# A change to a kernel

A Trainium2 kernel in raw Bass. Each change is traced through the code before it is run; then its result is given, and at the end why.

## The inputs

From the reference program:

~~~python
D_MODEL = 1024
BATCH = 1
SEQ = 1024
DEPTH = 1
CHUNK = 64
PLE_DIM = 256
HEAD_DIM = 64
SWA_HEADS = 8
SWA_KV_HEADS = 2
SWA_GROUP = SWA_HEADS // SWA_KV_HEADS
WINDOW = 128
SWA_BLOCK = WINDOW
FOX_HEADS = 8
FOX_BLOCK = 128
D_FF = 4 * D_MODEL
N_BRANCH = 2
RMS_EPS = 1e-6
SWA_Q = SWA_HEADS * HEAD_DIM
SWA_KV = SWA_KV_HEADS * HEAD_DIM
FOX_W = FOX_HEADS * HEAD_DIM
GATE_W = N_BRANCH * D_MODEL
SPLIT_POINTS = tuple(np.cumsum([SWA_Q, SWA_KV, SWA_KV, FOX_W, FOX_W, FOX_W, FOX_HEADS]).tolist())
D_IN = SPLIT_POINTS[-1] + GATE_W
N_MIXERS = 2
N_POOL_LAYERS = (DEPTH + N_MIXERS - 1) // N_MIXERS
N_GLA_LAYERS = DEPTH // N_MIXERS
POOL_WIDTH = D_MODEL
POOL_WINDOWS = (2, 4, 8, 16)
POOL_GROUPS = len(POOL_WINDOWS)
POOL_GROUP_DIM = POOL_WIDTH // POOL_GROUPS
GLA_HEADS = 4
GLA_KEY_WIDTH = D_MODEL // 2
GLA_VALUE_WIDTH = D_MODEL
GLA_HEAD_K = GLA_KEY_WIDTH // GLA_HEADS
GLA_HEAD_V = GLA_VALUE_WIDTH // GLA_HEADS
GLA_GATE_RANK = 16
GLA_GATE_NORMALIZER = 16.0
def setup_inputs(seed=0):
    out = dict(first_inputs(seed))
    for name, value in second_inputs(seed + 1).items():
        if name != "x":
            out[name + "_2"] = value
    return out
def setup_inputs(seed=0):
    import zlib
    import numpy as np
    out = dict(_drawn_inputs(seed))
    spreads = {}
    factors = {'g_mix': 7.282,
     'swa_sinks': 8.0,
     'g_mlp': 3.03,
     'g_ple': 8.0,
     'norm_w_2': 4.33,
     'pool_group_b_2': 5.348,
     'final_norm_w_2': 2.831}
    for name, (base, spread) in spreads.items():
        noise = np.random.default_rng([zlib.crc32(name.encode()), seed]).standard_normal(out[name].shape)
        drawn = base * np.exp(spread * noise) if base else spread * noise
        out[name] = __import__('jax').numpy.asarray(drawn.astype(out[name].dtype))
    for name, factor in factors.items():
        out[name] = (out[name] * factor).astype(out[name].dtype)
    return out
~~~

## The kernel

This version passes the check below. Parts that the changes do not touch are left out, as marked.

~~~python
from contextlib import ExitStack
import numpy as np
import concourse.bass as bass
from concourse import mybir
F32 = mybir.dt.float32
F32R = mybir.dt.float32r
ALU = mybir.AluOpType
ACT = mybir.ActivationFunctionType
P = 128
D = 1024
NT = 8
EPS = 1e-6
FAR = 1e38
K = 1024
# ... lines 15 to 20 left out
    def of(self, *key):
        return self.sem, self.place[key]
    def up(self, *key):
        assert self.keys[self.n] == key, (self.keys[self.n], key)
        self.n += 1
        return self.sem, self.step
    def all(self):
        return self.sem, self.end
# ... lines 29 to 31 left out
    def wait_ge(self, sem, n):
        if self.met.get(id(sem), 0) < n:
            self.met[id(sem)] = n
            self.eng.wait_ge(sem, n)
def build(nc, A, out):
    ctx = ExitStack()
    with ctx:
        def new_sem(name):
            return ctx.enter_context(nc.semaphore(name))
        def signal(name, keys):
            return Signal(new_sem(name), keys)
        def follows(prior, keys):
            return Signal(prior.sem, keys, prior.step, prior.end)
        def landing(name, keys):
            return Signal(new_sem(name), keys, 16)
# ... lines 47 to 49 left out
        def at(name, off, shape, dt=F32):
            n = int(np.prod(shape[1:])) * 4
            assert off + n <= SIZE, (name, off, n)
            return nc.alloc_sbuf_tensor_at(name, list(shape), dt, offset=ARENA0 + off)
# ... lines 54 to 61 left out
        GB = at("GB", o, [P, D])
        o += 4096
        OH = o
        H = at("H", OH, [P, NT, D])
        OU = OH + 32 * K
        UH = at("UH", OU, [P, NT, D], F32R)
        UL = at("UL", OU + 32 * K, [P, NT, D], F32R)
        OX = OU + 64 * K
# ... lines 70 to 73 left out
        PS = ctx.enter_context(nc.psum_tensor("PS", [P, 8, 512], F32))
        def bank(b, n=512):
            return PS[:, b, 0:n]
# ... lines 77 to 84 left out
        out_v = out.rearrange("b (t p) d -> p (b t) d", p=P)
# ... lines 86 to 92 left out
        w_pi, w_gr, w_po = mat("pool_in_w_2"), mat("pool_group_w_2"), mat("pool_out_w_2")
# ... lines 94 to 102 left out
        qa_d, qb_d, kb_d = (scratch(n, [4, 2, P, D]) for n in ("qa", "qb", "kb"))
# ... lines 104 to 122 left out
            def at(self, k, c0, c1):
                (r, s), a = ring(self.load_of(k)), (k % self.per) * self.width
                return RH[r][:, s, a + c0:a + c1], RL[r][:, s, a + c0:a + c1]
        def slab512(w, r0, c0, nk=8):
            idx = []
            for j in range(nk // 2):
                src = w[r0 + 256 * j:r0 + 256 * j + 256, c0:c0 + 512].rearrange("(k p) c -> p k c", p=P)
                idx.append(load([(lambda s: s.rearrange("p (k c) -> p k c", k=2), src)], 1024))
            return Slab(idx, 2, 512)
# ... lines 132 to 151 left out
        S_qb = slab512(w_in, 0, 768)
        S_kb = slab512(w_in, 0, 1280)
        S_vb = slab512(w_in, 0, 1792)
        S_y = [(slab512(w_fx, 0, 512 * j, 4), slab512(w_sa, 0, 512 * j, 4)) for j in range(2)]
        S_mx = [slab512(w_mix, 0, 512 * j) for j in range(2)]
# ... lines 157 to 163 stand in the diff
        w_high, w_low = signal("w_high", [(i,) for i in range(NL)]), signal("w_low", [(i,) for i in range(NL)])
        w_used = new_sem("w_used")
        used = {}
        ts = range(NT)
        consts_in, gain_in = landing("consts_in", [("c",)]), landing("gain_in", [(n,) for n in ("mix", "mlp", "ple", "final", "out")])
        gain2_in = landing("gain2_in", [("pool",)])
        small_in = landing("small_in", [(n,) for n in ("inv", "bf", "snk", "pgb", "psc")])
        x_in = [landing(f"x_in{t}", [(n,) for n in ("norm", "mix", "h2_out", "h2_in")]) for t in ts]
        late_first = [4, 5, 6, 7, 0, 1, 2, 3]
# ... lines 173 to 179 stand in the diff
        normed = signal("normed", [(s, t) for s in orders for t in orders[s]])
        turned, u_high = signal("turned", turns), signal("u_high", turns)
        u_low = signal("u_low", [v for v in turns if v[0] != "mlp"])
        def turned_before(s, t):
# ... lines 184 to 189 left out
        XT = [at(f"XT{i}", OX + 4096 * i, [P, D]) for i in ts]
        XM = [at(f"XM{i}", 8 * K + 4096 * i, [P, D]) for i in range(2)]
        XS = [at(f"XS{i}", OX + 48 * K + 4096 * i, [P, D]) for i in range(2)]
# ... lines 193 to 196 left out
        spill_sum, spill_high, spill_low = signal("spill_sum", spills), signal("spill_high", spills), signal("spill_low", spills)
# ... lines 198 to 206 left out
        each = [(t,) for t in ts]
# ... lines 208 to 218 left out
        QS = at("QS", OH, [P, 4, D], F32R)
        BIAS = at("BIAS", OX + 48 * K, [P, 8, 256])
        T = [at(f"T{i}", OH + (16 + 4 * i) * K, [P, D]) for i in range(2)]
        PRH, PRL = (at(f"PR{n}", OH + (24 + 4 * i) * K, [P, 2, 512], F32R) for i, n in enumerate("HL"))
        OA = [at("OA0", OX + 24 * K, [P, 2, D]), at("OA1", OX + 40 * K, [P, 2, D])]
# ... lines 224 to 230 stand in the diff
        w_end = [len(w_tiles[i]) - 1 for i in wins]
        def window_events():
            found = []
            for i in wins:
                at_ = 10 + 5.55 * i + 3 * (i // NT)
# ... lines 236 to 244 left out
        SWA = window_events()
# ... lines 246 to 258 left out
        w_biased = signal("w_biased", [(i, r, x) for i, r in of_kind(SWA, "bias") for x in range(2)])
        w_topped, w_shifted, w_sunk = (signal(n, of_kind(SWA, "maximum")) for n in ("w_topped", "w_shifted", "w_sunk"))
        w_sinked = signal("w_sinked", [(i,) for i, r in of_kind(SWA, "probs") if r == 0])
        w_expd = signal("w_expd", [(i, a) for i, r in of_kind(SWA, "probs") for a in (2 * r, 2 * r + 1)])
        w_summed, w_inverted = (signal(n, of_kind(SWA, "inverse")) for n in ("w_summed", "w_inverted"))
        w_normed = signal("w_normed", of_kind(SWA, "norm"))
        w_turned, w_phigh, w_plow = (signal(n, of_kind(SWA, "turn")) for n in ("w_turned", "w_phigh", "w_plow"))
# ... lines 266 to 268 left out
        def quarter(name, off, j, k, dt=F32):
            return at(name, off, [P, 8, 1024], dt)[:, 4 * j:4 * j + 4, 512 * k:512 * k + 512]
        def block(name, off, dt=F32):
            return at(name, off, [P, 4, 512], dt)[:, :, :]
# ... lines 273 to 315 left out
        VB = at("VB", OH, [P, 8, NT, P], F32R)
# ... lines 317 to 321 left out
        PFH, PFL = (at(f"PF{n}", OU + 40 * K + 8 * K * i, [P, 4, 512], F32R) for i, n in enumerate("HL"))
# ... lines 323 to 409 left out
        by_token = [(c, t) for c in range(2) for t in ts]
        mix_sum, mix_added = signal("mix_sum", by_token), signal("mix_added", by_token)
        class Kind:
            def __init__(self, p, bank, fresh):
                self.p, self.bank, self.fresh = p, bank, fresh
# ... lines 415 to 457 left out
        wb_in = [follows(spill_out[i], [(u,) for u in units]) for i in range(4)]
        wf_sum_first = follows(f_topped, [(0, v[0]) for v in first_sums])
        wf_sum = follows(o_low_end, [(u, v[0]) for u in range(1, 8) for v in sums_of(u)])
        all_steps = [(n,) for n in range(n_steps)]
        wf_high, wf_low = follows(f_expd, all_steps), follows(f_biased, all_steps)
        WH = [block(f"WH{i}", (32 * K, 40 * K)[i], F32R) for i in range(2)]
        made = [(n,) for n in range(n_steps) if not loaded(n)]
        af_high, af_low = follows(f_high, made), follows(f_inverted, made)
# ... lines 466 to 476 left out
        hid_sum = follows(tok_sum, [(u, v) for u in range(1, 8, 2) for v in ("S1", "S3", "S2", "S4")])
# ... lines 478 to 489 left out
        st_sum = follows(f_scored, [(n, s) for n in range(n_steps) for s in range(4)])
# ... lines 491 to 495 left out
        ff_into_h = follows(y_first, into_h_keys)
# ... lines 497 to 504 left out
        quarters = [(j, hf) for j in range(2) for hf in range(2)]
# ... lines 506 to 512 left out
        YH = [at(f"YH{i}", (OH, 0)[i], [P, 4, D], F32R) for i in range(2)]
        YL = [at(f"YL{i}", (OH, 0)[i] + 16 * K, [P, 4, D], F32R) for i in range(2)]
        YF = [at(f"YF{i}", (OH, 0)[i] + 16 * K, [P, 4, D]) for i in range(2)]
        PLH, PLL = (at(f"PL{n}", 32 * K + 8 * K * i, [P, 2, D], F32R) for i, n in enumerate("HL"))
        WN = [at(f"WN{i}", OX + 48 * K + 4160 * i, [P, 1040]) for i in range(2)]
        tiles = [(g, j) for g in range(4) for j in range(2)]
        po_first = [(0, 0), (1, 0), (0, 1), (1, 1)]
# ... lines 520 to 537 stand in the diff
            return pl_added.of(*pl_keys[n]) if n < 8 else pl_added_end.of(n - 8)
        u_bank = {}
        for t in ts:
            after = (t, t + 1) if t <= 4 else ((4, 5), (6, 7), (4, 5))[t - 5]
# ... lines 542 to 547 left out
        def tensor(pe):
# ... lines 549 to 551 left out
            def take(b, *by):
                if b in bank_by:
                    on.wait_ge(*bank_by[b])
                bank_by[b] = by
            def transposes(b, blocks):
                for n, src in enumerate(blocks):
                    ins = pe.transpose(PS[:, b, P * n:P * n + P], src, ident)
# ... lines 559 to 568 left out
            def products(groups, ks, release=(), between=None):
                for k in ks:
                    for n, (o_ap, slab, operands, ready, sums, key) in enumerate(groups):
                        ld = slab.load_of(k)
                        on.wait_ge(*w_low.of(ld))
                        on.wait_ge(*ready(k))
                        (sh, sl), (mh, ml) = operands(k)
                        first, last = k == ks[0], k == ks[-1]
                        done = n == len(groups) - 1 and slab in release and (last or slab.load_of(k + 1) != ld)
                        pe.matmul(o_ap, sh, mh, start=first, stop=False)
                        pe.matmul(o_ap, sh, ml, start=False, stop=False)
                        ins = pe.matmul(o_ap, sl, mh, start=False, stop=last)
                        if last and sums is not None:
                            ins.then_inc(*sums.up(*key))
                            if done:
                                used[ld] = sums.of(*key)
                        elif done:
                            n_used[0] += 1
                            ins.then_inc(w_used, 1)
                            used[ld] = (w_used, n_used[0])
                    if between and k in between:
                        between[k]()
# ... lines 591 to 593 left out
            def by_columns(slab, j, half, b, sums, key, ready, hi=UH, lo=UL, cols=(0, 512)):
                t0, t1 = 512 * half + cols[0], 512 * half + cols[1]
# ... lines 596 to 618 left out
            for t in ts:
# ... lines 620 to 622 left out
                for k in range(8):
# ... lines 624 to 627 left out
                    w_hi, _ = S_ms.at(k, 128, 264)
                    o_both = PS[:, b, 0:272].rearrange("p (a c) -> p a c", a=2)
                    if k < 7:
                        pe.matmul(o_both, UH[:, k, tok], both, start=(k == 0), stop=False)
                        ins = pe.matmul(PS[:, b, 0:136], UL[:, k, tok], w_hi, start=False, stop=False)
# ... lines 633 to 661 left out
            def window(kind, i, r):
                g, n, last = i // NT, i % NT, w_end[i]
                if kind == "scores":
                    b, s0 = 4 + r, P * w_tiles[i][0]
# ... lines 666 to 672 stand in the diff
                                            KD[:, g, part, s0:s0 + 256], start=(part == 0), stop=(part == 1))
                    ins.then_inc(*w_scored.up(i, r))
                elif kind == "turn":
                    w = P * len(w_tiles[i])
# ... lines 677 to 680 left out
                elif kind == "values":
                    if r == 0:
                        take(7, *w_added.of(i, 1))
                    on.wait_ge(*w_plow.of(i, r))
# ... lines 685 to 691 left out
            for n in g_steps:
                fresh = g_order[n][1] not in g_goes_on
                (mh, ml), wl = g_side(n), g_form(n)[1]
                for s in range(4):
# ... lines 696 to 700 left out
                    for k in range(4):
# ... lines 702 to 704 left out
                        ins = pe.matmul(bank(s), wl[:, k, q], mh[:, k, :], start=False, stop=(k == 3), skip_group_check=True)
# ... lines 706 to 850 left out
            for g in range(4):
                su, sg, sw = S_pi[g]
# ... lines 853 to 867 left out
                else:
# ... lines 869 to 872 left out
                    for n, (j, hf) in enumerate(quarters):
                        take(4 - b0 + n, *silu_done.of(g, j, hf))
                    products([columns(sg, g, j, hf, 4 - b0 + 2 * j + hf, ps_sum) for j, hf in quarters], range(8), [sg])
                b0 = 4 * (g % 2)
                for n, (j, hf) in enumerate(quarters):
# ... lines 878 to 895 stand in the diff
            def copy(dst, src, **more):
                return act.activation(dst, src, ACT.Copy, **more)
            def split_to(last):
                while n_split[0] <= min(last, NL - 1):
                    i = n_split[0]
                    n_split[0] += 1
                    n, (r, s) = loads[i][1], ring(i)
                    on.wait_ge(*raw_in[s].of(i, len(loads[i][0]) - 1))
                    copy(RH[r][:, s, 0:n], RAW[r][:, s, 0:n]).then_inc(*w_high.up(i))
            def square(s, t, junk, src):
                act.activation(junk, src, ACT.Square, accum_out=ssq[:, t:t + 1]).then_inc(*squared.up(s, t))
# ... lines 907 to 1210 left out
            def pooled(g, j):
# ... lines 1212 to 1214 left out
                if (g, j) != (0, 0):
                    on.wait_ge(*po_low.of(*tiles[2 * g + j - 1]))
                copy(WN[0][:, 16:1040], PS[:, b:b + 2, :].rearrange("p b c -> p (b c)")).then_inc(*po_copied.up(g, j))
                on.wait_ge(*po_main.of(g, j))
                on.wait_ge(*po_fixed.of(g, j))
                if g:
                    on.wait_ge(*pr_sum.of(g - 1, 1, 1))
                copy(PLH[:, j, :], WN[g % 2][:, 16:1040]).then_inc(*po_high.up(g, j))
            def silu(g, j, hf):
                tile = 2 * g + j
                on.wait_ge(*ps_sum.of(g, j, hf))
                for t in ts:
                    on.wait_ge(*x_in[t].of("h2_out"))
# ... lines 1228 to 1237 stand in the diff
            split_to(S_pi[0][1].idx[1])
            u_hi("pool", 7)
            for g in range(4):
                su, sg, sw = S_pi[g]
                if g == 0:
# ... lines 1243 to 1265 stand in the diff
            def less(dst, src, high):
                return dve.tensor_tensor(dst, src, high.bitcast(F32), ALU.subtract)
            def split_to(last):
                while n_split[0] <= min(last, NL - 1):
                    i = n_split[0]
                    n_split[0] += 1
                    n, (r, s) = loads[i][1], ring(i)
                    on.wait_ge(*w_high.of(i))
                    less(RL[r][:, s, 0:n], RAW[r][:, s, 0:n], RH[r][:, s, 0:n]).then_inc(*w_low.up(i))
            def scaled(t, dst, src, gain):
                return dve.scalar_tensor_tensor(out=dst, in0=src, scalar=rst[:, t:t + 1], in1=gain, op0=ALU.mult, op1=ALU.mult)
# ... lines 1277 to 1281 left out
            def norm(s, t, gain=GB):
                on.wait_ge(*rooted.of(s, t))
                if s == "mix":
                    on.wait_ge(*gain_in.of("mix"))
                    dst = XT[t]
                else:
                    on.wait_ge(*(gain2_in.of("pool") if s == "pool" else gain_in.of(s)))
                    on.wait_ge(*turned_before(s, t))
                    dst = (XM if s == "mlp" else XS)[t % 2]
# ... lines 1291 to 1561 left out
            def into_h(c, t, b, sums, dst, added, *key):
                d = slice(512 * c, 512 * c + 512)
                on.wait_ge(*sums)
                dve.tensor_tensor(dst[:, t, d], bank(b), dst[:, t, d], ALU.add).then_inc(*added.up(*key))
# ... lines 1566 to 1652 left out
            dve.tensor_tensor(UB[0, 0], UB[0, 1], UB[0, 0], ALU.subtract).then_inc(*tok_sum.up("T1"))
            on.wait_ge(*tok_sum.of("T1"))
            dve.tensor_tensor(T2F, UB[1, 1], UB[0, 0], ALU.subtract).then_inc(*tok_sum.up("T2"))
# ... lines 1656 to 1660 left out
            dve.tensor_tensor(UB[1, 0], T2F, UB[1, 0], ALU.subtract).then_inc(*tok_sum.up("T4"))
            dve.tensor_tensor(UB[0, 1], UB[1, 1], UB[0, 1], ALU.subtract).then_inc(*tok_sum.up("T3"))
# ... lines 1663 to 1788 left out
            def pooled(g, j):
# ... lines 1790 to 1792 left out
                for n in range(g + 1):
                    src, dst, s = WN[n % 2], WN[(n + 1) % 2], 1 << n
                    if s in (1, 4):
                        on.wait_ge(*ready)
                        dve.tensor_tensor(dst[:, 16:1040], src[:, 16:1040], src[:, 16 - s:1040 - s], ALU.add).then_inc(
                            *shift_dve.up(g, j, s))
                    ready = (shift_dve if s in (1, 4) else shift_pool).of(g, j, s)
                src, dst = WN[(g + 1) % 2], WN[g % 2]
                on.wait_ge(*ready)
                dve.scalar_tensor_tensor(out=dst[:, 32:1040], in0=src[:, 32:1040], scalar=1.0 / w, in1=u[:, 16:1024], op0=ALU.mult,
                                         op1=ALU.subtract).then_inc(*po_main.up(g, j))
                on.wait_ge(*small_in.all())
                dve.tensor_tensor(dst[:, 16:32], src[:, 16:32], INV[:, g, :], ALU.mult).then_inc(*po_edge.up(g, j))
                on.wait_ge(*po_edge.of(g, j))
# ... lines 1807 to 1812 stand in the diff
            u_lo("pool", 6)
            split_to(S_pi[0][1].idx[1])
            u_lo("pool", 7)
            for g in range(4):
                su, sg, sw = S_pi[g]
                if g == 0:
                    split_to(sg.idx[-1] + 4)
                    on.wait_ge(*turned.of("pool", 7, 1))
                    for n in range(2):
# ... lines 1822 to 1827 stand in the diff
                    split_to(sg.idx[-1] + 4)
                for j, hf in quarters:
                    tile = 2 * g + j
                    z = YF[tile // 4][:, tile % 4, 512 * hf:512 * hf + 512]
# ... lines 1832 to 1865 stand in the diff
                on.wait_ge(*squared.of(s, t))
                pool.tensor_scalar(rms[:, t:t + 1], ssq[:, t:t + 1], 1.0 / D, EPS, ALU.mult, ALU.add).then_inc(*meaned.up(s, t))
                on.wait_ge(*meaned.of(s, t))
                on.wait_ge(*half_set.of())
# ... lines 1870 to 1922 left out
            for n, (name, dst, a, b, op) in enumerate(first_sums):
# ... lines 1924 to 1932 left out
                pool.tensor_tensor(WF[place[dst]], WF[place[a]], WF[place[b]], op).then_inc(*wf_sum_first.up(0, name))
# ... lines 1934 to 1937 left out
            for t in late_first:
                on.wait_ge(*pl_gated.of(0, t))
                pool.tensor_tensor(H[:, t, 0:512], H[:, t, 0:512], SG[t % 4][:, :], ALU.add).then_inc(*pl_added.up(0, t))
            for s, t in squares[24:40]:
                root(s, t)
            for g, j in tiles:
                for n in (1, 3):
                    if n <= g:
                        src, dst, s = WN[n % 2], WN[(n + 1) % 2], 1 << n
# ... lines 1947 to 1953 stand in the diff
            def fetch(first, last=None):
                for i in range(first, first + 1 if last is None else last + 1):
                    r, s = ring(i)
                    if before_in_slot(i) is not None:
                        on.wait_ge(*used[before_in_slot(i)])
                    for n, (view, src) in enumerate(loads[i][0]):
                        sp.dma_start(view(RAW[r][:, s, :]), src).then_inc(*raw_in[s].up(i, n))
            def fetch_after(slab):
                end = (NL if slab.idx[0] >= N1 else N1) - 1
                fetch(slab.idx[0] + NRING, min(slab.idx[-1] + NRING, end))
            def x_to_h(t, what):
                sp.dma_start(H[:, t, :], x_v[:, t, :]).then_inc(*x_in[t].up(what))
            def gain(name, key):
                sp.dma_start(GB[:, :], row(name)).then_inc(*gain_in.up(key))
            def spill(v):
# ... lines 1969 to 1971 left out
                dst = spill_to[name][0][j, :, :, 512 * h:512 * h + 512].rearrange("a p c -> p a c")
# ... lines 1973 to 1976 left out
            def stack(dst, src, j, r, sig, *keys):
                own = slice(64 * r, 64 * r + 64)
                for part in range(2):
                    sp.dma_start(dst[64 * part:64 * part + 64, :].bitcast(F32), src[j, part, own, :]).then_inc(*sig.up(*keys[part]))
# ... lines 1981 to 1997 left out
            def store_block(name):
                on.wait_ge(*u_low.of("mix", 7, 1))
                for m, v in enumerate(u_quarter(*u_blocks[name])):
                    sp.dma_start(ug_d[name][m].rearrange("p (k c) -> p k c", k=4), v.bitcast(F32)).then_inc(*ug_out.up(name, m))
            def store_turned(name):
                on.wait_ge(*t_low.of(name))
                for m, v in enumerate((TH, TUL[:, t_place[name], :, :])):
                    sp.dma_start(ug_d[name][m].rearrange("p (k c) -> p k c", k=4), v.bitcast(F32)).then_inc(*t_out.up(name, m))
            def gate_block(u, name):
                i, j = int(name[1]) - 1, int(name[2]) - 1
                c = 2312 + D * u + 512 * i
                src = w_in[512 * j:512 * j + 512, c:c + 512]
                sp.dma_start(g_spot[0][g_place[u][name]], src.rearrange("(k p) c -> p k c", p=P)).then_inc(*gw_in[name].up(u))
# ... lines 2011 to 2017 stand in the diff
            store_block("B11")
            for v in spills[4:8]:
                spill(v)
            store_block("B12")
# ... lines 2022 to 2056 left out
            for n in g_steps:
                u, p = g_order[n]
                for s in range(4):
# ... lines 2060 to 2069 left out
                    if s == 1 and n == 13:
                        load_again("B21")
                    if (n, s) == (0, 1):
                        for v in spill_out:
                            on.wait_ge(*v.all())
# ... lines 2075 to 2081 stand in the diff
                if n == 9:
                    fetch(S_vb.idx[0], S_vb.idx[1])
                elif n == 12:
                    fetch(S_vb.idx[2], S_vb.idx[3])
# ... lines 2086 to 2088 left out
            def rows_free():
                on.wait_ge(*used[S_vb.idx[1]])
# ... lines 2091 to 2229 left out
            sp.dma_start(PST[:, :, :], p_v).then_inc(*p_in.up())
            def store_h2(t):
                on.wait_ge(*h2_normed.of(t))
                sp.dma_start(h2_d[:, t, :], H[:, t, :]).then_inc(*x_in[t].up("h2_out"))
            on.wait_ge(*st_sum.of(55, 3))
            sp.dma_start(GB2[:, :], row("norm_w_2")).then_inc(*gain2_in.up("pool"))
            on.wait_ge(*normed.of("ple", 3))
            gain("g_final", "final")
            fetch_after(S_pl[0][0])
            fetch_after(S_pl[0][1])
            for t in range(6):
                store_h2(t)
            fetch_after(S_pl[1][0])
# ... lines 2243 to 2261 stand in the diff
        @block.tensor
        def _(eng):
            tensor(eng)
        @block.scalar
        def _(eng):
            scalar(eng)
        @block.vector
        def _(eng):
            vector(eng)
        @block.gpsimd
        def _(eng):
            gpsimd(eng)
        @block.sync
        def _(eng):
# ... lines 2276 to 2295 left out
def kernel(**inputs):
# ... lines 2297 to 2307 left out
    for key, a in arrays.items():
        args[key[3:]] = nc.dram_tensor(key, a.shape, mybir.dt.from_np(a.dtype), kind="ExternalInput").ap()
# ... lines 2310 to 2313 left out
~~~

## The check

Each version is built for the chip and then run in the instruction-level simulator with its race detector on. The run must end, and the outputs must be finite and agree with the reference within bounds. A version can fail by a data race, a semaphore race, a deadlock, NaN or inf, wrong values, a read of memory that it has not written, or a refusal by the build. The simulator fills memory that was never written with NaN and refuses most reads of bytes that still belong to an earlier tile. The race detector takes semaphore waits and drains, with what follows from them, as order. Queue order serves between TensorE's matmuls and transposes, except in the row-tile case below; on another engine it does not order a compute instruction's write after an earlier compute instruction's read, whatever the distance. It also counts as data races, when nothing orders them, two engines on one PSUM bank and 32-partition quadrant, reads included; two matmuls from different row tiles of one tiling mode into one bank and quadrant; and two Pool instructions in which different Q7 cores both read or both write the same 16 partitions, the cores being counted from each operand's start partition. A wait on an engine's compute instruction covers its earlier compute instructions. Most reads of SBUF or PSUM bytes last written under another tensor's name are refused, padding included.

## Change 1, to the kernel above

~~~diff
--- before.py
+++ after.py
@@ -157,7 +157,6 @@
         N1 = len(loads)
         S_pl = [(slab512(w_pg, 0, 512 * c), slab512(w_pp, 0, 512 * c, 2)) for c in range(2)]
         S_pi = [(slab256(w_pi, 0, 256 * g), slab256(w_pi, 0, D + 256 * g), slab256(w_gr, 256 * g, 0, 2)) for g in range(4)]
-        S_po = [slab512(w_po, 0, 512 * j) for j in range(2)]
         NL = len(loads)
         raw_in = [landing(f"raw_in{s}", [(i, n) for i in range(NL) if ring(i)[1] == s for n in range(len(loads[i][0]))])
                   for s in range(NRING)]
@@ -173,7 +172,7 @@
         orders = {"mix": ts, "mlp": ts, "ple": late_first, "pool": ts}
         squares = [(s, t) for s in ("mix", "mlp", "ple") for t in orders[s]]
         squares += [("final", 0)] + [v for t in range(1, NT) for v in (("final", t), ("pool", t - 1))] + [("pool", 7)]
-        squares += [("out", t) for t in ts]
+        squares += [("out", t) for t in late_first]
         squared, meaned, rooted = signal("squared", squares), signal("meaned", squares), signal("rooted", squares)
         half_set = signal("half_set", [()])
         turns = [(s, t, q) for s in orders for t in orders[s] for q in range(2)]
@@ -224,7 +223,7 @@
         TMP = [at(f"TMP{i}", OGB + 2048 * i, [P, 512]) for i in range(2)]
         GST = [at(f"GST{i}", OX + 32 * K + 2048 * i, [P, 512]) for i in range(4)]
         mx, nm, es, den = (F[:, 16 * i:16 * i + 16] for i in range(4))
-        qs_in = [landing(f"qs_in{g}", [(a, n) for a in range(4) for n in range(2)]) for g in range(2)]
+        qs_in = [[landing(f"qs_in{g}{r}", [(a, n) for a in (2 * r, 2 * r + 1) for n in range(2)]) for r in range(2)] for g in range(2)]
         bias_in = landing("bias_in", [()])
         wins = range(2 * NT)
         w_tiles = [((i % NT - 1, i % NT) if i % NT else (0,)) for i in wins]
@@ -520,18 +519,46 @@
         pu_sum = signal("pu_sum", [(0, j, hf) for j, hf in po_first] + [(g, *v) for g in range(1, 4) for v in quarters])
         ps_sum = signal("ps_sum", [(0, 0, 0), (0, 1, 0), (0, 0, 1), (0, 1, 1)] + [(g, *v) for g in range(1, 4) for v in quarters])
         parts = [(g, *v) for g in range(4) for v in quarters]
-        pr_sum, silu_open, silu_done, mixed_done, y_high, y_low = (
-            follows(v, parts) for v in (spill_sum, spill_high, spill_low, w_biased, w_expd, w_plow))
+        pr_sum, silu_open, silu_done = (follows(v, parts) for v in (spill_sum, spill_high, spill_low))
+        last_parts = [(3, j, hf) for hf in range(2) for j in range(2)]
+        mixed_done = follows(w_biased, parts[:12] + last_parts)
+        y_high, y_low = (follows(v, [(g, j) for g in range(2) for j in range(2)]) for v in (w_expd, w_plow))
         po_copied, po_main, po_edge, po_fixed, po_high, po_low = (
             follows(v, tiles) for v in (w_sinked, w_topped, w_summed, w_inverted, w_phigh, w_added))
         shift_dve = signal("shift_dve", [(g, j, s) for g, j in tiles for s in (1, 4) if s < 2 << g])
         shift_pool = signal("shift_pool", [(g, j, s) for g, j in tiles for s in (2, 8) if s < 2 << g])
         pads_set = signal("pads_set", [(0,), (1,)])
         H2 = at("H2", OU, [P, NT, D])
-        RES = [at(f"RES{i}", OU + 32 * K + 4096 * i, [P, D]) for i in range(4)]
-        po_sum, out_added = signal("po_sum", by_token), signal("out_added", by_token)
-        res_normed = signal("res_normed", each)
-        res_out = [landing(f"res_out{i}", [(t,) for t in ts if t % 4 == i]) for i in range(4)]
+        po_kinds = [Kind(1, 0, True), Kind(2, 4, True), Kind(4, 4, True), Kind(6, 0, False), Kind(7, 0, False), Kind(5, 4, True),
+                    Kind(3, 4, False)]
+        o_steps = range(7)
+        po_sum = follows(st_sum, [(n, s) for n in o_steps for s in range(4)])
+        out_added = follows(ff_into_h, [(n, s, x) for n in (1, 0, 2, 3, 4, 5, 6) for s in range(4) for x in range(2 if n == 4 else 1)])
+        def out_freed(n, s):
+            return out_added.of(n, s, 1 if n == 4 else 0)
+        def halved(name, off, half, dt=F32):
+            return at(name, off, [P, 4, D], dt)[:, :, 512 * half:512 * half + 512]
+        OB11, OB12 = halved("OB11", OH, 1), halved("OB12", 0, 0)
+        OB21, OT2, OB22 = (block(n, OU + (32 + 8 * i) * K) for i, n in enumerate(("OB21", "OT2", "OB22")))
+        o_wide = [OB11, OB21, OB21, OT2, OB12, OB11, OB22]
+        OWH = [block(f"OWH{i}", OX + 12 * K * i, F32R) for i in range(2)]
+        o_wide_lo = [block("OWL0", OX + 24 * K, F32R), block("OWL1", OX + 36 * K, F32R), block("OWL2", OU + 32 * K, F32R),
+                     block("OWL3", OU + 40 * K, F32R), halved("OWL4", 0, 0, F32R), halved("OWL5", OH, 1, F32R),
+                     block("OWL6", OU + 48 * K, F32R)]
+        po_in = {n: follows(wb_in[i], [()]) for i, n in enumerate(("B11", "B12", "B21", "B22"))}
+        pw_sum = follows(wf_sum, [("T1",), ("T2",), ("T4",), ("T3",)])
+        pw_high, pw_low = (follows(v, [(n,) for n in o_steps]) for v in (wf_high, wf_low))
+        OA11, OA21, OA12, OA22 = (YF[i][:, :, 512 * h:512 * h + 512] for i in range(2) for h in range(2))
+        o_tok = [OA11, OA12, OA22, OA22, OA21, OA11, OA12]
+        OTH = [halved("OTH0", OH, 0, F32R), block("OTH1", OU + 56 * K, F32R), block("OTH2", 32 * K, F32R)]
+        o_tok_lo = [halved("OTL0", 0, 1, F32R), block("OTL1", OX + 48 * K, F32R), block("OTL2", 40 * K, F32R),
+                    halved("OTL3", 0, 1, F32R), halved("OTL4", OH + 16 * K, 1, F32R), halved("OTL5", OH + 16 * K, 0, F32R),
+                    halved("OTL6", 16 * K, 0, F32R)]
+        pt_sum = follows(hid_sum, [(v,) for v in ("S3", "S2", "S1", "S4")])
+        pt_high, pt_low = (follows(v, [(n,) for n in o_steps[1:]]) for v in (af_high, af_low))
+        JK = [at(f"JK{i}", OX + 36 * K + 4096 * i, [P, D]) for i in range(2)]
+        res_normed = signal("res_normed", [(t,) for t in late_first])
+        res_out = [landing(f"res_out{i}", [(t,) for t in late_first if t % 4 == i]) for i in range(4)]
         def both_of(v, e):
             return v.rearrange("p (j r c) -> p j r c", j=2, r=2)[:, :, e, :]
         def pl_free(n):
@@ -666,7 +693,7 @@
                     take(b, *w_biased.of(i, r, 1))
                     on.wait_ge(*kd_low.all())
                     on.wait_ge(*kd_high.all())
-                    on.wait_ge(*qs_in[g].all())
+                    on.wait_ge(*qs_in[g][r].all())
                     for x in range(2):
                         for part in range(2):
                             ins = pe.matmul(PS[:, b, 256 * x:256 * x + 256], QS[:, 2 * r + x, P * n:P * n + P],
@@ -878,18 +905,20 @@
                     take(b0 + n, *mixed_done.of(g, j, hf))
                 products([by_columns(sw, j, hf, b0 + n, pr_sum, (g, j, hf), lambda k: po_low.of(g, k), PLH, PLL)
                           for n, (j, hf) in enumerate(quarters)], range(2), [sw])
-            def way_out(c, t):
-                d = slice(P * t, P * t + P)
-                return (bank(t), S_po[c], lambda k: ((YH[k // 4][:, k % 4, d], YL[k // 4][:, k % 4, d]), S_po[c].at(k, 0, 512)),
-                        lambda k: y_low.of(k // 2, k % 2, t // 4), po_sum, (c, t))
-            for c in range(2):
-                for t0 in (0, 4):
-                    for t in range(t0, t0 + 4):
-                        take(t, *out_added.of(c, t))
-                        if c:
-                            products([way_out(c, t)], range(8), [S_po[c]] if t == 7 else ())
-                    if not c:
-                        products([way_out(c, t) for t in range(t0, t0 + 4)], range(8), [S_po[c]] if t0 else ())
+            for n in o_steps:
+                kind = po_kinds[n]
+                for s in range(4):
+                    b, q = kind.bank + s, slice(P * s, P * s + P)
+                    take(b, *out_freed(n, s))
+                    on.wait_ge(*pw_low.of(n))
+                    on.wait_ge(*(pt_low.of(n) if n else y_low.of(1, 1)))
+                    for k in range(4):
+                        sh, sl = OTH[n % 3][:, k, q], o_tok_lo[n][:, k, q]
+                        mh, ml = OWH[n % 2][:, k, :], o_wide_lo[n][:, k, :]
+                        pe.matmul(bank(b), sh, mh, start=(k == 0 and kind.fresh), stop=False, skip_group_check=True)
+                        pe.matmul(bank(b), sh, ml, start=False, stop=False, skip_group_check=True)
+                        ins = pe.matmul(bank(b), sl, mh, start=False, stop=(k == 3), skip_group_check=True)
+                    ins.then_inc(*po_sum.up(n, s))
         def scalar(act):
             on = Waits(act)
             n_split = [0]
@@ -1228,10 +1257,31 @@
                 on.wait_ge(*normed.of("pool", 7))
                 act.activation(YF[tile // 4][:, tile % 4, 512 * hf:512 * hf + 512], bank(4 - 4 * (g % 2) + 2 * j + hf),
                                ACT.Sigmoid).then_inc(*silu_open.up(g, j, hf))
-            def mixed(g, j, hf):
-                tile, d = 2 * g + j, slice(512 * hf, 512 * hf + 512)
-                on.wait_ge(*mixed_done.of(g, j, hf))
-                copy(YH[tile // 4][:, tile % 4, d], YF[tile // 4][:, tile % 4, d]).then_inc(*y_high.up(g, j, hf))
+            def mixed(g, j):
+                tile = 2 * g + j
+                on.wait_ge(*mixed_done.of(g, j, 0))
+                copy(OTH[0][:, tile, :], OA11[:, tile, :]).then_inc(*y_high.up(g, j))
+            def out_wide_high(n):
+                if n == 0:
+                    on.wait_ge(*po_in["B11"].of())
+                    on.wait_ge(*used[S_pi[2][2].idx[0]])
+                    on.wait_ge(*used[S_pi[3][0].idx[0]])
+                elif n == 1:
+                    on.wait_ge(*po_in["B21"].of())
+                    on.wait_ge(*used[S_pi[3][1].idx[0]])
+                    on.wait_ge(*used[S_pi[3][1].idx[1]])
+                else:
+                    on.wait_ge(*(po_in["B22"].of() if n == 6 else pw_sum.of({2: "T4", 3: "T2", 4: "T3", 5: "T1"}[n])))
+                    on.wait_ge(*po_sum.of(n - 2, 3))
+                copy(OWH[n % 2], o_wide[n]).then_inc(*pw_high.up(n))
+            def out_tok_high(n):
+                if n < 3:
+                    on.wait_ge(*mixed_done.of(3, 1, n - 1))
+                    on.wait_ge(*ps_sum.of(3, 1, 1))
+                else:
+                    on.wait_ge(*pt_sum.of({3: "S2", 4: "S3", 5: "S1", 6: "S4"}[n]))
+                    on.wait_ge(*po_sum.of(n - 3, 3))
+                copy(OTH[n % 3], o_tok[n]).then_inc(*pt_high.up(n))
             split_to(S_pi[0][1].idx[0])
             u_hi("pool", 5)
             u_hi("pool", 6)
@@ -1243,23 +1293,31 @@
                     split_to(sg.idx[-1] + 4)
                 else:
                     split_to(su.idx[-1] + 4)
+                if g == 3:
+                    out_wide_high(0)
                 for j in range(2):
                     pooled(g, j)
                 if 0 < g < 3:
                     split_to(sg.idx[-1] + 4)
                 for j, hf in quarters:
                     silu(g, j, hf)
-                split_to(sw.idx[-1] + 4 if g < 3 else sg.idx[-1] + 4)
-                for j, hf in quarters:
-                    mixed(g, j, hf)
-            split_to(NL - 1)
-            for t in ts:
-                on.wait_ge(*out_added.of(1, t))
-                if t >= 4:
-                    on.wait_ge(*res_out[t % 4].of(t - 4))
-                else:
-                    on.wait_ge(*ps_sum.of(3, 1, 1))
-                square("out", t, RES[t % 4][:, :], H2[:, t, :])
+                if g < 3:
+                    split_to(sw.idx[-1] + 4)
+                if g < 2:
+                    for j in range(2):
+                        mixed(g, j)
+            out_wide_high(1)
+            out_tok_high(1)
+            out_tok_high(2)
+            for n in range(2, 7):
+                out_wide_high(n)
+                if n < 6:
+                    out_tok_high(n + 1)
+            for i, t in enumerate(late_first):
+                on.wait_ge(*(out_added.of(5, t - 4, 0) if t >= 4 else out_added.of(6, t, 0)))
+                if i >= 2:
+                    on.wait_ge(*squared.of("out", late_first[i - 2]))
+                square("out", t, JK[t % 2][:, :], H2[:, t, :])
         def vector(dve):
             on = Waits(dve)
             n_split = [0]
@@ -1807,6 +1865,30 @@
                 dve.tensor_tensor(dst[:, 16:32], dst[:, 16:32], u[:, 0:16], ALU.subtract).then_inc(*po_fixed.up(g, j))
                 on.wait_ge(*po_high.of(g, j))
                 less(PLL[:, j, :], dst[:, 16:1040], PLH[:, j, :]).then_inc(*po_low.up(g, j))
+            def out_wide_low(n):
+                on.wait_ge(*pw_high.of(n))
+                if n == 4:
+                    on.wait_ge(*pw_sum.of("T3"))
+                less(o_wide_lo[n], o_wide[n], OWH[n % 2]).then_inc(*pw_low.up(n))
+            def out_wide_sum(name):
+                if name == "T1":
+                    on.wait_ge(*po_in["B12"].of())
+                    on.wait_ge(*pw_low.of(0))
+                    ins = dve.tensor_tensor(OB11, OB12, OB11, ALU.subtract)
+                elif name == "T3":
+                    on.wait_ge(*po_in["B22"].of())
+                    on.wait_ge(*pw_sum.of("T1"))
+                    ins = dve.tensor_tensor(OB12, OB22, OB12, ALU.subtract)
+                elif name == "T2":
+                    on.wait_ge(*ps_sum.of(3, 1, 1))
+                    on.wait_ge(*po_in["B22"].of())
+                    on.wait_ge(*pw_sum.of("T1"))
+                    ins = dve.tensor_tensor(OT2, OB22, OB11, ALU.subtract)
+                else:
+                    on.wait_ge(*pw_low.of(1))
+                    on.wait_ge(*pw_sum.of("T2"))
+                    ins = dve.tensor_tensor(OB21, OT2, OB21, ALU.subtract)
+                ins.then_inc(*pw_sum.up(name))
             split_to(S_pi[0][1].idx[0])
             u_lo("pool", 5)
             norm("pool", 7, GB2)
@@ -1822,6 +1904,11 @@
                         dve.memset(WN[n][:, 0:16], 0.0).then_inc(*pads_set.up(n))
                 else:
                     split_to(su.idx[-1] + 4)
+                if g == 3:
+                    on.wait_ge(*mixed_done.of(1, 1, 1))
+                    dve.tensor_tensor(OA21, OA11, OA21, ALU.subtract).then_inc(*pt_sum.up("S3"))
+                    out_wide_low(0)
+                    out_wide_sum("T1")
                 for j in range(2):
                     pooled(g, j)
                 if 0 < g < 3:
@@ -1832,34 +1919,96 @@
                     on.wait_ge(*silu_open.of(g, j, hf))
                     dve.scalar_tensor_tensor(out=z, in0=bank(4 - 4 * (g % 2) + 2 * j + hf), scalar=psc[:, tile:tile + 1], in1=z,
                                              op0=ALU.mult, op1=ALU.mult).then_inc(*silu_done.up(g, j, hf))
-                split_to(sw.idx[-1] + 4 if g < 3 else sg.idx[-1] + 4)
-                for j, hf in quarters:
+                if g < 3:
+                    split_to(sw.idx[-1] + 4)
+                for _, j, hf in parts[4 * g:4 * g + 4] if g < 3 else last_parts:
                     tile, d = 2 * g + j, slice(512 * hf, 512 * hf + 512)
-                    q, i = tile // 4, tile % 4
-                    y = YF[q][:, i, d]
+                    y = YF[tile // 4][:, tile % 4, d]
                     on.wait_ge(*pr_sum.of(g, j, hf))
                     on.wait_ge(*silu_done.of(g, j, hf))
                     dve.scalar_tensor_tensor(out=y, in0=bank(4 * (g % 2) + 2 * j + hf), scalar=pgb[:, tile:tile + 1], in1=y,
                                              op0=ALU.add, op1=ALU.mult).then_inc(*mixed_done.up(g, j, hf))
-                    on.wait_ge(*y_high.of(g, j, hf))
-                    less(YL[q][:, i, d], y, YH[q][:, i, d]).then_inc(*y_low.up(g, j, hf))
+                    if g < 2 and hf == 0:
+                        on.wait_ge(*y_high.of(g, j))
+                        less(o_tok_lo[0][:, tile, :], y, OTH[0][:, tile, :]).then_inc(*y_low.up(g, j))
+            def out_tok_low(n):
+                on.wait_ge(*pt_high.of(n))
+                if n == 1:
+                    on.wait_ge(*po_low.of(3, 1))
+                elif n == 2:
+                    on.wait_ge(*pr_sum.of(3, 1, 1))
+                elif n == 3:
+                    on.wait_ge(*po_sum.of(0, 3))
+                elif n == 4:
+                    on.wait_ge(*pt_sum.of("S2"))
+                elif n == 6:
+                    on.wait_ge(*pt_sum.of("S4"))
+                less(o_tok_lo[n], o_tok[n], OTH[n % 3]).then_inc(*pt_low.up(n))
+            def out_tok_sum(name):
+                if name == "S2":
+                    on.wait_ge(*pt_low.of(2))
+                    ins = dve.tensor_tensor(OA22, OA22, OA21, ALU.subtract)
+                elif name == "S1":
+                    on.wait_ge(*y_low.of(1, 1))
+                    on.wait_ge(*pt_sum.of("S2"))
+                    ins = dve.tensor_tensor(OA11, OA22, OA11, ALU.add)
+                else:
+                    on.wait_ge(*pt_low.of(1))
+                    on.wait_ge(*pt_sum.of("S2"))
+                    ins = dve.tensor_tensor(OA12, OA12, OA22, ALU.subtract)
+                ins.then_inc(*pt_sum.up(name))
+            def out_sum(n, s):
+                t = 4 + s if n in (2, 4, 5) else s
+                on.wait_ge(*po_sum.of(n, s))
+                on.wait_ge(*x_in[t].of("h2_in"))
+                for x in range(2 if n == 4 else 1):
+                    q = x if n == 4 else (0, 0, 0, 1, 0, 1, 1)[n]
+                    prior = {0: (1, 0), 4: (2, 0), 5: (4, 1), 6: (3, 0)}.get(n)
+                    if prior is not None and (n, x) != (4, 1):
+                        on.wait_ge(*out_added.of(prior[0], s, prior[1]))
+                    h = H2[:, t, 512 * q:512 * q + 512]
+                    dve.tensor_tensor(h, h, bank(po_kinds[n].bank + s), ALU.subtract if n == 2 else ALU.add).then_inc(
+                        *out_added.up(n, s, x))
+            def out_sums(n):
+                for s in range(4):
+                    out_sum(n, s)
             def out_step(t):
                 on.wait_ge(*rooted.of("out", t))
                 on.wait_ge(*gain_in.of("out"))
-                scaled(t, RES[t % 4][:, :], H2[:, t, :], GB[:, :]).then_inc(*res_normed.up(t))
-            split_to(S_pi[3][2].idx[-1] + 4)
-            for t in ts:
-                if t == 4:
-                    split_to(NL - 3)
-                on.wait_ge(*x_in[t].of("h2_in"))
-                into_h(0, t, t, po_sum.of(0, t), H2, out_added, 0, t)
-            split_to(NL - 1)
-            for t in ts:
-                on.wait_ge(*out_added.of(0, t))
-                into_h(1, t, t, po_sum.of(1, t), H2, out_added, 1, t)
-                if t:
-                    out_step(t - 1)
+                scaled(t, H2[:, t, :], H2[:, t, :], GB[:, :]).then_inc(*res_normed.up(t))
+            out_wide_low(1)
+            out_tok_low(1)
+            out_tok_low(2)
+            out_wide_sum("T2")
+            out_wide_sum("T4")
+            out_tok_sum("S2")
+            out_wide_low(2)
+            out_sums(1)
+            out_sums(0)
+            out_tok_low(3)
+            out_wide_low(3)
+            out_wide_sum("T3")
+            out_tok_low(4)
+            out_sums(2)
+            out_tok_sum("S1")
+            out_wide_low(4)
+            out_tok_low(5)
+            out_tok_sum("S4")
+            out_sums(3)
+            out_wide_low(5)
+            out_tok_low(6)
+            out_sums(4)
+            out_wide_low(6)
+            out_sum(5, 0)
+            for s in range(1, 4):
+                out_sum(5, s)
+                out_step(3 + s)
+            out_sum(6, 0)
             out_step(7)
+            for s in range(1, 4):
+                out_sum(6, s)
+                out_step(s - 1)
+            out_step(3)
         def gpsimd(pool):
             on = Waits(pool)
             def root(s, t):
@@ -1947,7 +2096,7 @@
                         on.wait_ge(*shift_dve.of(g, j, s // 2))
                         pool.tensor_tensor(dst[:, 16:1040], src[:, 16:1040], src[:, 16 - s:1040 - s], ALU.add).then_inc(
                             *shift_pool.up(g, j, s))
-            for t in ts:
+            for t in late_first:
                 root("out", t)
         def sync(sp):
             on = Waits(sp)
@@ -2011,7 +2160,9 @@
             def queries(g):
                 for a in range(4):
                     spilled("qa", 2 * g + a // 2)
-                    stack(QS[:, a, :], qa_d, 2 * g + a // 2, a % 2, qs_in[g], (a, 0), (a, 1))
+                    if g:
+                        on.wait_ge(*w_biased.of(NT - 1, a // 2, 1))
+                    stack(QS[:, a, :], qa_d, 2 * g + a // 2, a % 2, qs_in[g][a // 2], (a, 0), (a, 1))
             for v in spills[0:4]:
                 spill(v)
             fetch_after(S_qa)
@@ -2075,7 +2226,6 @@
                         sp.dma_start(BIAS[:, :, :], A["c_bias"]).then_inc(*bias_in.up())
                     for step in (8 * n + 2 * s, 8 * n + 2 * s + 1):
                         if ("queries", NT - 1, 0) in swa_steps[step]:
-                            on.wait_ge(*w_biased.of(NT - 1, 1, 1))
                             queries(1)
                     on.wait_ge(*gate_copied.of(n, s))
                     sp.dma_start(gates_d[u, p - 1, s, :, :], GST[s][:, :]).then_inc(*gate_out[s].up(n, s))
@@ -2243,19 +2393,27 @@
             fetch_after(S_pl[1][1])
             store_h2(6)
             store_h2(7)
-            for g in range(4):
+            def out_block(name, dst):
+                i, j = 512 * int(name[1]) - 512, 512 * int(name[2]) - 512
+                sp.dma_start(dst, w_po[i:i + 512, j:j + 512].rearrange("(k p) c -> p k c", p=P)).then_inc(*po_in[name].up())
+            for g in range(3):
                 for slab in S_pi[g]:
                     fetch_after(slab)
-            on.wait_ge(*normed.of("pool", 7))
+                if g == 1:
+                    for t in ts:
+                        on.wait_ge(*x_in[t].of("h2_out"))
+                    on.wait_ge(*normed.of("pool", 7))
+                    out_block("B11", OB11)
+                    out_block("B12", OB12)
             gain("final_norm_w_2", "out")
             on.wait_ge(*ps_sum.of(3, 1, 1))
+            out_block("B21", OB21)
+            out_block("B22", OB22)
             for t in ts:
-                on.wait_ge(*x_in[t].of("h2_out"))
                 sp.dma_start(H2[:, t, :], h2_d[:, t, :]).then_inc(*x_in[t].up("h2_in"))
-            fetch_after(S_po[0])
-            for t in ts:
+            for t in late_first:
                 on.wait_ge(*res_normed.of(t))
-                sp.dma_start(out_v[:, t, :], RES[t % 4][:, :]).then_inc(*res_out[t % 4].up(t))
+                sp.dma_start(out_v[:, t, :], H2[:, t, :]).then_inc(*res_out[t % 4].up(t))
             for s in res_out:
                 on.wait_ge(*s.all())
         block = ctx.enter_context(nc.Block())
~~~

### Trace

1. Inventory, in diff order.
- `S_po` and its loads go; `NL` ends at `S_pi`.
- `squares` for "out" follow `late_first`.
- `qs_in[g]` becomes `qs_in[g][r]`.
- Signals: `mixed_done`, `y_high`, `y_low` rekeyed; `po_sum`, `out_added`, `po_in`, `pw_*`, `pt_*` follow older semaphores. Buffers `OB*`, `OT2`, `OWH`, `OWL*`, `OTH*`, `OTL*`, `JK`; `RES` goes.
- PE: seven-product loop on banks 0-7.
- ACT: `mixed`, `out_wide_high`, `out_tok_high`, new square loop.
- DVE: wide/token sums and lows, `out_sum`, `out_step` in place in `H2`.
- Pool: root order. SP: `queries` waits, `out_block`, fetch loop over `range(3)`, output from `H2`.

2. Do the seven products form the result? `YF[i]` holds K half i and `h` picks the token half, so the unpacking gives A11, A21, A12, A22. S3 = A11-A21; S2 = A22-S3; S1 = S2+A11 = A21+A22; S4 = A12-S2. T1 = B12-B11; T2 = B22-T1; T3 = B22-B12; T4 = T2-B21. Pairs n=0..6: A11·B11, A12·B21, A22·T4, S2·T2, S3·T3, S1·T1, S4·B22. Banks 0-3 hold P1, then P1+P6, then P1+P6+P7. Banks 4-7 hold P2, P4, P5, then P5+P3. `out_sum`: C11 gets P2 and P1; C21 gets -P4 (n=2) and U3; C22 gets U3 and P5; C12 gets U2 and P5+P3. Correct.

3. Does accumulation hold? n=3, 4 and 6 have `fresh` False, so no start. Each bank was started whole by n=0 or n=5, and the PSUM page of the Trainium skill says reads by VectorE leave the written bits alone. The additions land on the intended sums.

4. Bank conflicts? `take(b, *out_freed(n, s))`: n=3 waits for `out_added(0,s)`, n=4 for `(3,s)`, n=5 for `(2,s)`, n=6 for `(5,s)`; n=4 is freed by x=1. n=0 and n=1 take the banks left by `silu_done` and `mixed_done` of g=3. Closed.

5. Signal orders. `out_added` keys 1,0,2,3,4,5,6 match the calls of `out_sums`. `pw_sum`: T1 in g=3, then T2, T4, T3. `pt_sum`: S3, S2, S1, S4. `pt_low`: 1 to 6. `mixed_done` ends in `last_parts`, and DVE walks `last_parts` for g=3. `res_normed`: steps 4,5,6, then 7, 0, 1, 2, 3. All agree.

6. Cyclic wait? ACT runs w1,t1,t2,w2,t3,w3,t4,w4,t5,w5,t6,w6. DVE runs w1,t1,t2,T2,T4,S2,w2,sums1,sums0,t3,w3,T3,t4,sums2,S1,w4,t5,S4,sums3,w5,t6,sums4,w6. ACT w4 needs T3 and `po_sum(2,3)`; T3 precedes DVE t4, and PE n=2 needs only w2, t2 and sums1. ACT w5 needs `po_sum(3,3)`; PE n=3 needs w3, t3 and sums0, all issued before. DVE sums3 comes before w5, so PE n=4 can start. DVE sums4 needs PE n=4 (w4, t4). ACT w6 needs `po_sum(4,3)`. No cycle.

7. In g=3 ACT stalls in `out_wide_high(0)` on B11, `used[S_pi[2][2].idx[0]]` and `used[S_pi[3][0].idx[0]]`. PE's g=3 first product needs splits already reached: `split_to(su.idx[-1] + 4)` is capped at NL-1. B11 is issued by SP after the S_pi[1] fetches and `normed("pool",7)`, neither depending on ACT's g=3. Closed.

8. Are all loads fetched with `range(3)`? A pool group has 2+2+1 loads, b to b+19 in all. `fetch_after(S_pi[2][2])` reaches b+14+NRING, so b+19 needs NRING of at least 5. NRING's line is left out. The awaited loads b+14, b+15, b+17, b+18 fit six slots: `S_pl` has 10 loads, so b+14 is N1+24, slot 0 of six. If high takes 24 KiB at OX and raw and low share the next 24 KiB, `OWH0` (OX+0..8K) and `OWL0` (24..32K) lie over slots 0 and 1, `OWH1` (12..20K) and `OWL1` (36..44K) over slots 3 and 4. Those are exactly the awaited loads; b+19 in slot 5 is untouched. The layout is inferred, the wait lists match it.

9. Who owned the other bytes? `OB21`, `OT2`, `OB22`, `OTH1` cover `UL`; DMA, DVE T2 and ACT t1 all have `ps_sum(3,1,1)`. `H2` likewise. `OTL1` at OX+48K covers `WN`: waits `po_low(3,1)`. `OTH2`/`OTL2` cover `PLH`/`PLL`: after `mixed_done(3,1,1)` and `pr_sum(3,1,1)`. `OB11` is half 1 at OH, `OTH0` half 0: disjoint; H was released by `h2_out` and `normed`. `OTL0` and `OB12` split 0..16K the same way.

10. In-place lows under new names. `OWL2` over `OB21` follows T4 through `pw_high(2)`. `OWL3` over `OT2`: T4 read `OT2`, and ACT awaited T4 before `pw_high(3)`. `OWL4` and `OWL5` follow T3, T1 and T2; `OWL6` over `OB22` is after T3. `OTL4` over A21 waits S2; no later line reads `OA21`. `OTL5` and `OTL6` cover S1 and S4, with S1 the last other reader of `OA11`. `OTL3` over `OTL0` waits `po_sum(0,3)`. No read under a stale name.

11. DVE to DVE order. S2 reads S3's output: `pt_low(2)` is a later DVE tick, so it covers S3. S1 overwrites `OA11` after `y_low(1,1)` and S2. T1 overwrites `OB11` after `pw_low(0)`. `out_sum` names `prior` for each second addition to one spot; (4,1) is the first for C22. Closed.

12. Out tail. Square of t>=4 waits `out_added(5,t-4,0)`, after P4, U3 and P5; t<4 waits n=6. `JK` lies on `OWL1`, last read by PE n=1, behind those waits; reuse waits for `squared` two back, same parity. `scaled` in place follows `rooted`. Each `res_out` semaphore gets two DMAs in flight, but only the total is awaited, and the DMA page of the Trainium skill says a full count means landed.

13. Queries. `QS[:, a]` is rewritten for g=1 after `w_biased(7, a//2, 1)`, hence after the scores of that r. PE waits `qs_in[1][r].all()`, its own two slots and four DMAs. Splitting the semaphore makes the total per r exact. Closed.

14. Reused semaphores. PE increments `st_sum` and `po_sum`; DVE owns `tok_sum`, which `hid_sum` follows. `po_in` keeps step 16. The increments of `wf_sum` and `ff_into_h` are left out, so nothing counts against them.

15. Nothing printed fails. The riskiest access is `OWH`/`OWL` over the ring while g=3 still runs, closed by the `used[...]` waits in `out_wide_high`, with the slot layout inferred. The forecast is a pass.

Verdict before the run: it passes the check (chance of passing: 82 in 100).

### Result

The version passed the check. It also gave the right result on a Trainium2 chip.

## Why change 1 passed

A near version read memory that it had not written, or went out of bounds:

~~~text
RuntimeError: Attempt to read data for sbuf tensor OA11_226 (id: 184) accessed memory that's potentially conflicting with
  - YF0_205 (line 53, 
~~~

From that version to this one:

~~~diff
--- before.py
+++ after.py
@@ -549,6 +549,5 @@
         pw_sum = follows(wf_sum, [("T1",), ("T2",), ("T4",), ("T3",)])
         pw_high, pw_low = (follows(v, [(n,) for n in o_steps]) for v in (wf_high, wf_low))
-        OA11, OA21, OA12, OA22 = (halved(n, off + 16 * K, i % 2) for i, (n, off) in enumerate(
-            (("OA11", OH), ("OA21", OH), ("OA12", 0), ("OA22", 0))))
+        OA11, OA21, OA12, OA22 = (YF[i][:, :, 512 * h:512 * h + 512] for i in range(2) for h in range(2))
         o_tok = [OA11, OA12, OA22, OA22, OA21, OA11, OA12]
         OTH = [halved("OTH0", OH, 0, F32R), block("OTH1", OU + 56 * K, F32R), block("OTH2", 32 * K, F32R)]
~~~

The tightest place is the naming of gate output `y`. ACT and DVE write it through `YF[tile // 4]`, in `silu` and in the product with `pgb`. The new code reads the same bytes as Strassen operands. The line that keeps this legal is `OA11, OA21, OA12, OA22 = (YF[i][:, :, 512 * h:512 * h + 512] for i in range(2) for h in range(2))`: slices of the tensor that wrote them.

The near version allocated `OA11` and its fellows with `halved` at `off + 16 * K`. Those are the same addresses and halves, but new tensors. Its message names `OA11_226` against `YF0_205`. The first such read in the printed program order is likely ACT's `copy(OTH[0][:, tile, :], OA11[:, tile, :])` in `mixed`; the message does not name the instruction. The deciding rule is the check's: most reads of bytes last written under another tensor's name are refused. The addresses are equal, so the refusal concerns names; no chip run of the near version is shown.

The other aliases hold because each is written under its own name before it is read: `OWL2` over `OB21`, `OTL4` over `OA21`, `OWL5` over `OB11`. Each in-place `less` reads the old name, and PE reads only the new one.

The trace in hindsight. The forecast was right. Step 10 decided the naming question with "No read under a stale name", and step 2 had read the operands as halves of `YF[i]`. Neither step stated that `y` is written through `YF` and read through `OA11`, so the one line the near version got wrong was covered but never singled out; step 15 ranked the ring overlap as riskiest instead. Step 8 rested on left-out lines for NRING, the six slots and the ring layout, and said so; step 14 left the increments of `wf_sum` and `ff_into_h` open. The pass shows no fault from either in the simulator, and the right chip result agrees for that run.

To carry over. When a change gives finished buffers new operand names, check for each whether it is a slice of the tensor that wrote the bytes or a fresh allocation at the same address; this check refuses most reads through the latter.
